# Dilated attention phase: longer lag for the value matmuls and output drain, with a new order of work in the scalar and vector loops

A Trainium2 kernel in raw Bass, reviewed for correctness before it was run.

## The reference

~~~python
import math
import jax, jax.numpy as jnp
from jax import lax
import numpy as np
D_MODEL = 1024
BATCH = 1
SEQ = 2048
DEPTH = 1
HEAD_DIM = 64
N_HEADS_A = 8
N_HEADS_B = 8
WIDTH_A = N_HEADS_A * HEAD_DIM
WIDTH_B = N_HEADS_B * HEAD_DIM
MIX_WIDTH = WIDTH_A + WIDTH_B
IN_SIZES = (WIDTH_A, WIDTH_A, WIDTH_A, WIDTH_B, WIDTH_B, WIDTH_B, MIX_WIDTH)
IN_COLS = sum(IN_SIZES)
DILATED_CONFIGS = ((128, 1), (512, 4), (2048, 16))
BLK = 128
N_BUCKETS = 32
MAX_DISTANCE = 2048
LN_EPS = 1e-5
DEEPNORM_ALPHA = (2.0 * DEPTH) ** 0.25
DEEPNORM_BETA = (8.0 * DEPTH) ** -0.25
kernel_name = "hybrid_dilated_stickbreaking_deepnorm"
def layer_norm(x, g, b):
    xf = x.astype(jnp.float32)
    mu = jnp.mean(xf, axis=-1, keepdims=True)
    var = jnp.mean(jnp.square(xf - mu), axis=-1, keepdims=True)
    y = (xf - mu) * lax.rsqrt(var + LN_EPS) * g.astype(jnp.float32) + b.astype(jnp.float32)
    return y.astype(x.dtype)
def t5_bucket(dist):
    max_exact = N_BUCKETS // 2
    n = np.maximum(dist, 1).astype(np.float32)
    large = max_exact + (np.log(n / max_exact) / math.log(MAX_DISTANCE / max_exact)
                         * (N_BUCKETS - max_exact)).astype(np.int32)
    large = np.minimum(large, N_BUCKETS - 1)
    return np.where(dist < max_exact, dist, large).astype(np.int32)
def dilated_branch(q, k, v, rel_bias, window, dil):
    b, t, h, dh = q.shape
    wc = window // dil
    tc = t // dil
    nb = -(-tc // BLK)
    pad = nb * BLK - tc
    def fold(a):
        a = a.reshape(b, tc, dil, h, dh).transpose(0, 2, 1, 3, 4)
        a = jnp.pad(a, ((0, 0), (0, 0), (0, pad), (0, 0), (0, 0)))
        return a.reshape(b, dil, nb, BLK, h, dh)
    def with_prev(a):
        prev = jnp.pad(a[:, :, :-1], ((0, 0), (0, 0), (1, 0), (0, 0), (0, 0), (0, 0)))
        return jnp.concatenate([prev, a], axis=3)
    def unfold(a):
        trailing = a.shape[4:]
        a = a.reshape((b, dil, nb * BLK) + trailing)[:, :, :tc]
        return jnp.swapaxes(a, 1, 2).reshape((b, t) + trailing)
    qf = fold(q)
    kf = with_prev(fold(k))
    vf = with_prev(fold(v))
    i = np.arange(BLK)[:, None]
    j = np.arange(2 * BLK)[None, :]
    delta = BLK + i - j
    band = (delta >= 0) & (delta <= wc)
    valid = band[None] & ((np.arange(nb)[:, None, None] > 0) | (j[None] >= BLK))
    bucket = t5_bucket(np.clip(delta, 0, wc) * dil)
    bias = jnp.transpose(rel_bias[bucket], (2, 0, 1)).astype(jnp.float32)
    s = jnp.einsum('brnqhd,brnkhd->brnhqk', qf, kf).astype(jnp.float32) / math.sqrt(dh) + bias
    s = jnp.where(valid[:, None], s, -jnp.inf)
    m = jnp.max(s, axis=-1, keepdims=True)
    p = jnp.exp(s - m)
    den = jnp.sum(p, axis=-1)
    o = jnp.einsum('brnhqk,brnkhd->brnqhd', p.astype(v.dtype), vf).astype(jnp.float32)
    o = o / jnp.swapaxes(den, -1, -2)[..., None]
    lse = jnp.swapaxes(m[..., 0] + jnp.log(den), -1, -2)
    return unfold(o), unfold(lse)
def dilated_mixture(q, k, v, rel_bias):
    outs, lses = [], []
    for window, dil in DILATED_CONFIGS:
        o, lse = dilated_branch(q, k, v, rel_bias, window, dil)
        outs.append(o)
        lses.append(lse)
    w = jax.nn.softmax(jnp.stack(lses, axis=0), axis=0)
    y = jnp.sum(w[..., None] * jnp.stack(outs, axis=0), axis=0)
    return y.astype(q.dtype)
def stick_breaking(q, k, v):
    b, t, h, dh = q.shape
    nb = t // BLK
    qb = q.reshape(b, nb, BLK, h, dh).transpose(1, 0, 2, 3, 4)
    starts = jnp.arange(nb, dtype=jnp.int32) * BLK
    kpos = jnp.arange(t, dtype=jnp.int32)
    scale = 1.0 / math.sqrt(dh)
    def one_block(args):
        qblk, start = args
        z = jnp.einsum('bqhd,bkhd->bhqk', qblk, k).astype(jnp.float32) * scale
        qpos = start + jnp.arange(BLK, dtype=jnp.int32)
        causal = kpos[None, :] < qpos[:, None]
        log_beta = jax.nn.log_sigmoid(z)
        log1m = jnp.where(causal, jax.nn.log_sigmoid(-z), 0.0)
        after = lax.cumsum(log1m, axis=3, reverse=True) - log1m
        a = jnp.where(causal, jnp.exp(log_beta + after), 0.0)
        return jnp.einsum('bhqk,bkhd->bqhd', a.astype(v.dtype), v)
    out = lax.map(one_block, (qb, starts))
    return out.transpose(1, 0, 2, 3, 4).reshape(b, t, h, dh)
def setup_inputs(seed: int = 0) -> dict:
    key = jax.random.key(seed)
    ks = jax.random.split(key, 10)
    x = jax.random.normal(ks[0], (BATCH, SEQ, D_MODEL), jnp.float32)
    ln0_g = 1.0 + 0.02 * jax.random.normal(ks[1], (D_MODEL,), jnp.float32)
    ln0_b = 0.02 * jax.random.normal(ks[2], (D_MODEL,), jnp.float32)
    col_scale = np.ones((IN_COLS,), np.float32)
    offs = np.concatenate([[0], np.cumsum(IN_SIZES)])
    col_scale[offs[2]:offs[3]] = DEEPNORM_BETA
    col_scale[offs[5]:offs[6]] = DEEPNORM_BETA
    w_in = (jax.random.normal(ks[3], (DEPTH, D_MODEL, IN_COLS), jnp.float32)
            * (D_MODEL ** -0.5) * jnp.asarray(col_scale))
    w_out = (jax.random.normal(ks[4], (DEPTH, MIX_WIDTH, D_MODEL), jnp.float32)
             * (MIX_WIDTH ** -0.5) * DEEPNORM_BETA)
    b_out = 0.02 * jax.random.normal(ks[5], (DEPTH, D_MODEL), jnp.float32)
    ln_g = 1.0 + 0.02 * jax.random.normal(ks[6], (DEPTH, D_MODEL), jnp.float32)
    ln_b = 0.02 * jax.random.normal(ks[7], (DEPTH, D_MODEL), jnp.float32)
    rel_bias = 0.5 * jax.random.normal(ks[8], (N_BUCKETS, N_HEADS_A), jnp.float32)
    return {"x": x, "ln0_g": ln0_g, "ln0_b": ln0_b, "w_in": w_in, "w_out": w_out,
            "b_out": b_out, "ln_g": ln_g, "ln_b": ln_b, "rel_bias": rel_bias}
def reference(x, ln0_g, ln0_b, w_in, w_out, b_out, ln_g, ln_b, rel_bias):
    b, t, _ = x.shape
    split_at = [int(s) for s in np.cumsum(IN_SIZES)[:-1]]
    h = layer_norm(x, ln0_g, ln0_b)
    for l in range(DEPTH):
        proj = jnp.einsum('btd,dc->btc', h, w_in[l])
        qa, ka, va, qb, kb, vb, gate = jnp.split(proj, split_at, axis=-1)
        heads_a = lambda a: a.reshape(b, t, N_HEADS_A, HEAD_DIM)
        heads_b = lambda a: a.reshape(b, t, N_HEADS_B, HEAD_DIM)
        ya = dilated_mixture(heads_a(qa), heads_a(ka), heads_a(va), rel_bias).reshape(b, t, WIDTH_A)
        yb = stick_breaking(heads_b(qb), heads_b(kb), heads_b(vb)).reshape(b, t, WIDTH_B)
        y = jnp.concatenate([ya, yb], axis=-1) * jax.nn.silu(gate)
        out = jnp.einsum('btc,cd->btd', y, w_out[l]) + b_out[l]
        h = layer_norm(DEEPNORM_ALPHA * h + out, ln_g[l], ln_b[l])
    return h
_drawn_inputs = setup_inputs
def setup_inputs(seed=0):
    import zlib
    import numpy as np
    out = dict(_drawn_inputs(seed))
    spreads = {}
    factors = {'ln0_b': 2.73, 'b_out': 3.228, 'ln_g': 2.74, 'ln_b': 2.868, 'rel_bias': 8.0}
    for name, (base, spread) in spreads.items():
        noise = np.random.default_rng([zlib.crc32(name.encode()), seed]).standard_normal(out[name].shape)
        drawn = base * np.exp(spread * noise) if base else spread * noise
        out[name] = __import__('jax').numpy.asarray(drawn.astype(out[name].dtype))
    for name, factor in factors.items():
        out[name] = (out[name] * factor).astype(out[name].dtype)
    return out
~~~

## The kernel before

This version passed the check below.

Parts that the change does not touch are left out, as marked.

~~~python
from contextlib import ExitStack
import numpy as np
import concourse.bass as bass
from concourse import mybir
F32 = mybir.dt.float32
F32R = mybir.dt.float32r
ALU = mybir.AluOpType
ACT = mybir.ActivationFunctionType
T = 2048
D = 1024
DH = 64
HEADS = 8
WIDTH = HEADS * DH
IN_COLS = 6 * WIDTH + 2 * WIDTH
GATE_COL = 6 * WIDTH
P = 128
KD = D // P
TB = T // P
CH = 512
NCH = T // CH
QB = CH // P
DILATIONS = (1, 4, 16)
BAND = 128
N_BUCKETS = 32
MAX_DISTANCE = 2048
TOE = 3 * P
MASKED = -1e30
EPS = 1e-5
ALPHA = 2.0 ** 0.25
SCALE = DH ** -0.5
ROW = DH + 2
# ... lines 32 to 63 left out
class Memory:
    def __init__(self, nc, stack):
        self.nc, self.stack = nc, stack
    def sb(self, name, shape, dtype=F32):
        return self.stack.enter_context(self.nc.sbuf_tensor(name, shape, dtype))
    def ps(self, name, shape=(P, CH)):
        return self.stack.enter_context(self.nc.psum_tensor(name, list(shape), F32))
# ... lines 71 to 76 left out
    def sem(self, name):
        return self.stack.enter_context(self.nc.semaphore(name))
def norm_phase(nc, x, ln_g, ln_b, rel_bias, onehot, toe, ident, mv, rstd, h_hi, h_lo):
    GROUPS = TB // QB
    STEPS = GROUPS * KD
    X_SLOTS, XH_SLOTS, FULL_SLOTS, T_SLOTS = 4, 8, 3, 4
    DVE_HIGH = [g * KD + k for g in range(GROUPS) for k in ((1, 3, 5, 7) if g == GROUPS - 1 else ())]
    POOL_LOW = [g * KD + k for g in range(GROUPS) for k in (() if g == GROUPS - 1 else (6,))]
    ACT_HIGH = [step for step in range(STEPS) if step not in DVE_HIGH]
    DVE_LOW = [step for step in range(STEPS) if step not in POOL_LOW]
    def count(step, steps):
        return sum(s <= step for s in steps)
    with ExitStack() as stack:
# ... lines 90 to 110 left out
        def wait_high(eng, step):
            if step in DVE_HIGH:
                eng.wait_ge(dve_high_done, count(step, DVE_HIGH))
            else:
                eng.wait_ge(act_high_done, count(step, ACT_HIGH))
        def low_part(eng, step, done):
            g, k = divmod(step, KD)
            wait_high(eng, step)
# ... lines 119 to 133 left out
        def _(pool):
# ... lines 135 to 150 left out
            for g in range(GROUPS + 1):
# ... lines 152 to 156 left out
                for step in before:
                    low_part(pool, step, pool_low_done)
                    pool.wait_ge(pool_low_done, count(step, POOL_LOW))
        @block.vector
        def _(dve):
# ... lines 162 to 175 left out
            def parts(step):
# ... lines 177 to 181 left out
                if step not in POOL_LOW:
                    low_part(dve, step, dve_low_done)
            for g in range(GROUPS + 1):
                for k in range(KD):
# ... lines 186 to 239 left out
SEGMENTS = (("qk", 0, 0, 8), ("qk", 3 * WIDTH, 2 * WIDTH, 8), ("gate", GATE_COL, 0, 8),
            ("va", 2 * WIDTH, 0, 4), ("vb", 5 * WIDTH, 0, 4))
W_TILES = sum(s[3] for s in SEGMENTS)
# ... lines 243 to 247 left out
def projection_phase(nc, w_tiles, toe, toe_d, qk_hi_d, qk_lo_d, gate_d, va_d, vb_d, ident, h_hi, h_lo):
    TILES = 2
    STEPS = TILES * NCH
    V_TILES = 24
    with ExitStack() as stack:
# ... lines 253 to 391 left out
        def _(dve):
# ... lines 393 to 395 left out
            def split_weights(slot, n):
# ... lines 397 to 400 left out
                dve.tensor_tensor(w_lo[slot][:], w_raw[slot][:], w_hi[slot][:].bitcast(F32),
                                  ALU.subtract).then_inc(w_split, 1)
            def low_part(base, it, s):
                j, ch = divmod(s, NCH)
                cols = slice(ch * CH, (ch + 1) * CH)
# ... lines 406 to 409 left out
            for kind, row, turns, before in segments():
                base = before * NCH
                def turn(it):
                    for s in range(STEPS):
# ... lines 414 to 428 left out
                        else:
# ... lines 430 to 432 left out
                            if kind == "va" and s >= 1:
                                low_part(base, it, s - 1)
                        if ch == 0 and not (kind == "vb" and it == turns - 1 and j == TILES - 1):
                            split_weights(1 - j, before + at(it, TILES, j + 1))
                    if kind == "va":
                        low_part(base, it, STEPS - 1)
                if kind == "vb":
                    for it in range(turns):
# ... lines 441 to 444 left out
class HeadTiles:
    QK_LOADS = 5
# ... lines 447 to 465 left out
def stick_phase(nc, heads, qk_hi_d, qk_lo_d, gate_d, vb_d, toe_d, selector, mask, ident, y_d):
    TURN_HEADS = 2
    TURNS = HEADS // TURN_HEADS
    UNITS = [(par, g, c) for par in range(TURN_HEADS) for g in range(NCH) for c in range(g, -1, -1)]
    STEPS = len(UNITS) * QB
    GROUPS = TURN_HEADS * NCH
    W_SLOTS = 16
    TRANSPOSE_LAG, HIGH_LAG, LOW_LAG, VALUES_LAG = 7, 8, 8, 11
    Q_ROW, K_ROW = 2 * WIDTH, 3 * WIDTH
    with ExitStack() as stack:
# ... lines 476 to 485 left out
        W = m.ring("W", W_SLOTS, [P, CH])
# ... lines 487 to 507 left out
        QK, V, REST = HeadTiles.QK_LOADS, 3, HeadTiles.QK_LOADS + 1
# ... lines 509 to 660 left out
        def _(act):
# ... lines 662 to 671 left out
            def high_part(it, u, j):
# ... lines 673 to 677 left out
                act.activation(WT_hi[n % 4][:, cols], t_ps[n % 4][:, cols], ACT.Copy).then_inc(hi_done, 1)
            def copy_low(it, u):
                par, g, c = UNITS[u]
                n = group_index(par, g)
# ... lines 682 to 684 left out
            with act.Fori(0, TURNS) as it:
                for s in range(STEPS + VALUES_LAG + 2):
                    if 0 <= s - HIGH_LAG < STEPS:
                        high_part(it, (s - HIGH_LAG) // QB, (s - HIGH_LAG) % QB)
                    if s < STEPS:
                        survive(it, s // QB, s % QB)
                    u, i = divmod(s - VALUES_LAG - 1, QB)
                    if u >= 0 and i == QB - 1 and UNITS[u][2] == 0:
                        copy_low(it, u)
        @block.vector
        def _(dve):
            dve.sem_inc(scan_done, 4)
            dve.sem_inc(lo_done, 4)
            dve.sem_inc(sum_done, 2)
            def scan(it, u, i):
                par, g, c = UNITS[u]
                n = turn_index(u) + i
                width = keys(i, g, c)
                dve.wait_ge(w_done, 2 + at(it, STEPS, n + 1))
                dve.wait_ge(t_done, at(it, STEPS, turn_index(u) + QB))
                if c == g:
                    first = 1.0
                    above = ones_above[:, CH - width:CH]
                else:
                    dve.wait_ge(scan_done, 4 + at(it, STEPS, n - QB + 1))
                    first = W[(n - QB) % W_SLOTS][:, 0:1]
                    above = zeros[:, 0:width]
                dve.tensor_tensor_scan(W[n % W_SLOTS][:, 0:width][:, ::-1], w[n % 4][:, 0:width][:, ::-1],
                                       above[:, ::-1], first, ALU.mult, ALU.max).then_inc(scan_done, 1)
            def low_part(it, u, j):
                par, g, c = UNITS[u]
                n = turn_index(u) + j
                cols = slice(first_block(j, g, c) * P, CH)
                dve.wait_ge(hi_done, at(it, STEPS, n + 1))
                dve.wait_ge(av_done, at(it, STEPS, n + 1))
                dve.tensor_tensor(WT_lo[n % 4][:, cols], t_ps[n % 4][:, cols],
                                  WT_hi[n % 4][:, cols].bitcast(F32), ALU.subtract).then_inc(lo_done, 1)
            def add_halves(it, u):
                par, g, c = UNITS[u]
                n = group_index(par, g)
                dve.wait_ge(low_copied, 2 + at(it, GROUPS, n + 1))
                dve.wait_ge(y_done, at(it, GROUPS, n + 1))
                dve.tensor_tensor(y_sum[n % 2][:], o_ps[g % 2][0:DH, :], o_low[n % 2][:],
                                  ALU.add).then_inc(sum_done, 1)
            dve.memset(q_lo0[0][DH:P, :].bitcast(F32), 0.0).then_inc(zeros_set, 1)
            dve.wait_ge(sel_loaded, 16)
            dve.tensor_copy(sel[:], sel_f[:]).then_inc(sel_done, 1)
            dve.wait_ge(mask_loaded, 16)
            dve.wait_ge(pool_zeros_set, 1)
            with dve.Fori(0, TURNS) as it:
                for s in range(STEPS + VALUES_LAG + 2):
                    if s < STEPS:
                        scan(it, s // QB, s % QB)
                    if 0 <= s - LOW_LAG < STEPS:
                        low_part(it, (s - LOW_LAG) // QB, (s - LOW_LAG) % QB)
                    u, i = divmod(s - VALUES_LAG - 1, QB)
                    if u >= 0 and i == QB - 1 and UNITS[u][2] == 0:
                        add_halves(it, u)
def dilated_phase(nc, heads, qk_hi_d, qk_lo_d, gate_d, va_d, toe_d, ident, y_d):
    TURN_HEADS = 2
    PAIRS = HEADS // TURN_HEADS
    NTILE = TB
    ORDER = (2, 1, 0)
    def tiles_of(c):
        per = TB // DILATIONS[c]
        return [(r * per + n, r, n) for r in range(DILATIONS[c]) for n in range(per)]
    def make_bunches():
        out = []
        for c in ORDER:
            tiles, size = tiles_of(c), (4 if c == 2 else 2)
            for a in range(0, NTILE, size):
                col, bunch = 0, []
                for idx, r, n in tiles[a:a + size]:
                    nk = 1 if n == 0 else 2
                    bunch.append((c, idx, r, n, nk, col))
                    col += nk * P
                out.append((bunch, col))
        return out
    BUNCHES = make_bunches()
    NB = len(BUNCHES)
    STEPS = TURN_HEADS * NB
    OBANKS = 3 * NTILE // 4
    def bank_of(c, idx):
        return ORDER.index(c) * (NTILE // 4) + idx // 4
    LAG_T, LAG_H, LAG_L, LAG_V, LAG_O = 2, 2, 2, 3, 4
    WEIGH_AT, PAIR_AT = 2, 11
    SCORE_SLOTS, PART_SLOTS = 4, 4
    BANKS_AFTER = [[bank for bank in range(OBANKS)
                    if bank in [bank_of(t[0], t[1]) for t in bunch if t[1] % 4 == 3]] for bunch, _ in BUNCHES]
    with ExitStack() as stack:
        m = Memory(nc, stack)
        k_both, q_hi2, q_lo0, bias = heads.k_both, heads.q_hi2, heads.q_lo0, heads.bias
        v = [m.ring(f"va{c}_", 2, [P, TB, 2 * DH], F32R) for c in range(3)]
        neg_s = m.ring("neg_s", SCORE_SLOTS, [P, CH])
        prob = m.ring("prob", SCORE_SLOTS, [P, CH])
        PT_hi = m.ring("PT_hi", PART_SLOTS, [P, CH], F32R)
        PT_lo = m.ring("PT_lo", PART_SLOTS, [P, CH], F32R)
        o_low = m.ring("oa_low", 2, [P, 4, DH])
        rows = m.ring("rows", 2, [P, 3, NTILE, ROW])
        moved = m.sb("moved", [P, 2, NTILE, ROW])
        neg_m = m.sb("neg_m", [P, NTILE])
        diff = m.sb("diff", [P, 3, NTILE])
        weight = m.sb("weight", [P, 3, NTILE])
        den = m.sb("den", [P, 3, NTILE])
        factor = m.sb("factor", [P, 3, NTILE])
        y_pos = m.sb("y_pos", [P, TB, P])
        term = m.sb("term", [P, TB, DH])
        gate = m.sb("gate_a", [P, T])
        y_out = m.ring("ya_out", 2, [P, CH])
        s_ps, t_ps = m.banks("s_ps", 2), m.banks("pt_ps", 2)
        o_ps, y_ps = m.banks("oa_ps", 2), m.banks("y_ps", 2)
        move_d = [[nc.dram_tensor(f"move{c}{i}_d", [T, ROW], F32) for i in range(2)] for c in (1, 2)]
        qk_loaded, bias_loaded = heads.qk_loaded, heads.bias_loaded
        v_loaded = [m.sems(f"va{c}_loaded", 2) for c in range(3)]
        gate_loaded = m.sem("gate_a_loaded")
        s_done, min_done, exp_done = m.sem("s_done"), m.sem("min_done"), m.sem("exp_done")
        pt_done, hi_done, lo_done = m.sem("pt_done"), m.sem("pt_hi_done"), m.sem("pt_lo_done")
        pv_done, low_copied, rows_done = m.sem("pv_done"), m.sem("oa_low_copied"), m.sem("rows_done")
        rows_moved, rows_back = m.sem("rows_moved"), m.sem("rows_back")
        passed = m.sem("a_passed")
        small, diff_done, weigh_done = m.sem("small_step"), m.sem("diff_done"), m.sem("weigh_done")
        exp_small = m.sem("exp_small")
        pool_step, merged = m.sem("pool_step"), m.sem("merged")
        last_step, last_merged = m.sem("last_step"), m.sem("last_merged")
        y_done, gated = m.sem("y_transposed"), m.sem("gated")
        y_stored = m.sems("a_y_stored", 2)
        V_LOADS = (2, 4, 2)
        MOVES = 5
        SMALL = 6
        block = stack.enter_context(nc.Block())
        @block.sync
        def _(sp):
            def load_values(head, par):
                src = va_d[bass.ds(head, 1), :, :, :].rearrange("o t a d -> (o t) (a d)")
                for r in (0, 8):
                    sp.dma_start(v[2][par][:, r:r + 8, :].bitcast(F32),
                                 src.rearrange("(p r) x -> p r x", r=16)[:, r:r + 8, :]) \
                        .then_inc(v_loaded[2][par], 16)
                for r in range(4):
                    sp.dma_start(v[1][par][:, 4 * r:4 * r + 4, :].bitcast(F32),
                                 src.rearrange("(n p r) x -> r p n x", p=P, r=4)[r]) \
                        .then_inc(v_loaded[1][par], 16)
                for p in (0, DH):
                    sp.dma_start(v[0][par][p:p + DH].bitcast(F32),
                                 src.rearrange("(n p) x -> p n x", p=P)[p:p + DH]) \
                        .then_inc(v_loaded[0][par], 16)
            def finish(pair):
                for ch in range(NCH):
                    sp.wait_ge(gated, 2 + at(pair, NCH, ch + 1))
                    sp.dma_start(y_d[bass.ds(pair * P, P), ch * CH:(ch + 1) * CH],
                                 y_out[ch % 2][:]).then_inc(y_stored[ch % 2], 16)
            def load_gate(pair):
                sp.dma_start(gate[:], gate_d[bass.ds(pair * P, P), :]).then_inc(gate_loaded, 16)
            def move(it, par):
                h = at(it, 2, par)
                sp.wait_ge(rows_done, 2 + at(it, 2 * OBANKS, par * OBANKS + bank_of(2, NTILE - 1) + 1))
                sp.dma_start(move_d[1][par][:, :].rearrange("(p r) x -> p r x", r=DILATIONS[2]),
                             rows[par][:, 2, :, :]).then_inc(rows_moved, 16)
                sp.wait_ge(rows_done, 2 + at(it, 2 * OBANKS, par * OBANKS + bank_of(1, NTILE - 1) + 1))
                out = move_d[0][par][:, :].rearrange("(n p r) x -> r p n x", p=P, r=DILATIONS[1])
                for r in range(DILATIONS[1]):
                    sp.dma_start(out[r], rows[par][:, 1, 4 * r:4 * r + 4, :]).then_inc(rows_moved, 16)
                sp.wait_ge(merged, h + 1)
                sp.wait_ge(rows_moved, h * (16 * MOVES) + 16 * MOVES)
                for c in (1, 2):
                    sp.dma_start(moved[:, c - 1, :, :],
# ... lines 851 to 872 left out
        def _(pe):
# ... lines 874 to 876 left out
            def scores(it, b):
                par, bunch = b // NB, BUNCHES[b % NB][0]
                if b % NB == 0:
                    pe.wait_ge(qk_loaded[par], at(it, 16 * HeadTiles.QK_LOADS, 16 * HeadTiles.QK_LOADS))
                pe.wait_ge(min_done, at(it, STEPS, b + 1))
# ... lines 882 to 886 left out
                    k = slice(k0, k0 + d * (nk * P - 1) + 1, d)
                    out = s_ps[b % 2][:, col:col + nk * P]
                    pe.matmul(out, q_hi2[par][:, q], k_both[par][:, k], start=True, stop=False)
                    last = pe.matmul(out, q_lo0[par][:, q], k_both[par][:, k], start=False, stop=True)
                last.then_inc(s_done, 1)
            def transpose_weights(it, b):
                width = BUNCHES[b % NB][1]
                pe.wait_ge(exp_done, SCORE_SLOTS + at(it, STEPS, b + 1))
                pe.wait_ge(lo_done, at(it, STEPS, b + 1))
                for col in range(0, width, P):
                    last = pe.transpose(t_ps[b % 2][:, col:col + P], prob[b % SCORE_SLOTS][:, col:col + P], ident[:])
                last.then_inc(pt_done, 1)
            def values(it, b):
                par, bunch = b // NB, BUNCHES[b % NB][0]
                pe.wait_ge(lo_done, 2 + at(it, STEPS, b + 1))
                for c, idx, r, n, nk, col in bunch:
                    bank = par * OBANKS + bank_of(c, idx)
                    if idx == 0:
                        pe.wait_ge(v_loaded[c][par], at(it, 16 * V_LOADS[c], 16 * V_LOADS[c]))
                    if idx % 4 == 0:
                        pe.wait_ge(rows_done, at(it, 2 * OBANKS, bank + 1))
                    out = o_ps[bank % 2][:, (idx % 4) * P:(idx % 4 + 1) * P]
                    for kb in range(nk):
                        w = slice(col + kb * P, col + (kb + 1) * P)
                        vk = v[c][par][:, idx - nk + 1 + kb, :]
                        pe.matmul(out, PT_hi[b % PART_SLOTS][:, w], vk, start=(kb == 0), stop=False)
                        last = pe.matmul(out, PT_lo[b % PART_SLOTS][:, w], vk, start=False, stop=(kb == nk - 1))
                last.then_inc(pv_done, 1)
            def transpose_pair(pair, last_pair=False):
                pe.wait_ge(merged, 1 + at(pair, 2, 1 if last_pair else 2))
                for ch in range(NCH):
                    if last_pair:
                        pe.wait_ge(last_merged, ch + 1)
                    pe.wait_ge(gated, at(pair, NCH, ch + 1))
                    for j in range(4):
                        last = pe.transpose(y_ps[ch % 2][:, j * P:(j + 1) * P],
                                            y_pos[:, ch * 4 + j, :], ident[:])
                    last.then_inc(y_done, 1)
            def turn(it, pair_before):
                for s in range(STEPS + LAG_V):
                    if s < STEPS:
                        scores(it, s)
                    if 0 <= s - LAG_T < STEPS:
                        transpose_weights(it, s - LAG_T)
                    if s >= LAG_V:
                        values(it, s - LAG_V)
                    if s == PAIR_AT and pair_before is not None:
                        transpose_pair(pair_before)
            turn(0, None)
            with pe.Fori(1, PAIRS) as it:
                turn(it, it - 1)
            transpose_pair(PAIRS - 1, last_pair=True)
        @block.scalar
        def _(act):
            act.sem_inc(exp_done, SCORE_SLOTS)
            act.sem_inc(low_copied, 2)
            def weights(it, b):
                par, bunch = b // NB, BUNCHES[b % NB][0]
                act.wait_ge(min_done, 2 + at(it, STEPS, b + 1))
                act.wait_ge(pt_done, at(it, STEPS, b + 1))
                for c, idx, r, n, nk, col in bunch:
                    last = act.activation(prob[b % SCORE_SLOTS][:, col:col + nk * P], neg_s[b % SCORE_SLOTS][:, col:col + nk * P],
                                          ACT.Exp, scale=-1.0, bias=rows[par][:, c, idx, DH:DH + 1],
                                          accum_out=rows[par][:, c, idx, DH + 1:DH + 2])
                last.then_inc(exp_done, 1)
            def high_part(it, b):
                width = BUNCHES[b % NB][1]
                act.wait_ge(pt_done, SCORE_SLOTS + at(it, STEPS, b + 1))
                act.wait_ge(pv_done, at(it, STEPS, b + 1))
                act.activation(PT_hi[b % PART_SLOTS][:, 0:width], t_ps[b % 2][:, 0:width], ACT.Copy).then_inc(hi_done, 1)
            def copy_low(it, par, bank, b):
                n = par * OBANKS + bank
                act.wait_ge(pv_done, PART_SLOTS + at(it, STEPS, b + 1))
                act.wait_ge(rows_done, at(it, 2 * OBANKS, n + 1))
                src = o_ps[n % 2][:].rearrange("p (i a d) -> p i a d", i=4, a=2)
                act.activation(o_low[n % 2][:], src[:, :, 1, :], ACT.Copy).then_inc(low_copied, 1)
            def exp_weights(it, par):
                act.wait_ge(diff_done, at(it, 2, par + 1))
                act.activation(weight[:], diff[:], ACT.Exp).then_inc(exp_small, 1)
            def turn(it, before):
                for s in range(STEPS + LAG_O + 1):
                    if 0 <= s - LAG_H < STEPS:
                        high_part(it, s - LAG_H)
                    if s < STEPS:
                        weights(it, s)
                    b = s - LAG_O
                    if 0 <= b < STEPS:
                        for bank in BANKS_AFTER[b % NB]:
                            copy_low(it, b // NB, bank, b)
                    if s == WEIGH_AT + NB:
                        exp_weights(it, 0)
                    if s == WEIGH_AT and before is not None:
                        exp_weights(before, 1)
            turn(0, None)
            with act.Fori(1, PAIRS) as it:
                turn(it, it - 1)
            exp_weights(PAIRS - 1, 1)
        @block.vector
        def _(dve):
            dve.sem_inc(min_done, 2)
            dve.sem_inc(lo_done, 2)
            dve.sem_inc(rows_done, 2)
            dve.sem_inc(gated, 2)
            def minima(it, b):
                par, bunch = b // NB, BUNCHES[b % NB][0]
                if b % NB == 0:
                    dve.wait_ge(bias_loaded[par], at(it, 48, 48))
                    if not (isinstance(it, int) and it == 0):
                        dve.wait_ge(merged, 1 + at(it, 2, par - 1))
                dve.wait_ge(s_done, at(it, STEPS, b + 1))
                dve.wait_ge(exp_done, at(it, STEPS, b + 1))
                dve.sem_inc(passed, 1)
                for c, idx, r, n, nk, col in bunch:
                    last = dve.tensor_tensor_reduce(
                        out=neg_s[b % SCORE_SLOTS][:, col:col + nk * P], in0=s_ps[b % 2][:, col:col + nk * P],
                        in1=bias[par][:, c, (2 - nk) * P:2 * P], scale=-SCALE, scalar=3e38,
                        op0=ALU.add, op1=ALU.min, accum_out=rows[par][:, c, idx, DH:DH + 1])
                last.then_inc(min_done, 1)
            def low_part(it, b):
                width = BUNCHES[b % NB][1]
                dve.wait_ge(hi_done, at(it, STEPS, b + 1))
                dve.wait_ge(pv_done, at(it, STEPS, b + 1))
                dve.tensor_tensor(PT_lo[b % PART_SLOTS][:, 0:width], t_ps[b % 2][:, 0:width],
                                  PT_hi[b % PART_SLOTS][:, 0:width].bitcast(F32), ALU.subtract).then_inc(lo_done, 1)
            def add_halves(it, par, bank, b):
                n = par * OBANKS + bank
                dve.wait_ge(low_copied, 2 + at(it, 2 * OBANKS, n + 1))
                src = o_ps[n % 2][:].rearrange("p (i a d) -> p i a d", i=4, a=2)
                c, quad = ORDER[bank // 4], bank % 4
                dve.tensor_tensor(rows[par][:, c, 4 * quad:4 * quad + 4, 0:DH], src[:, :, 0, :],
                                  o_low[n % 2][:], ALU.add).then_inc(rows_done, 1)
            def stat(par, c, k):
                t = rows[par][:, 0, :, :] if c == 0 else moved[:, c - 1, :, :]
                return t[:, :, DH + k]
            def step(ins, it, par, k):
                ins.then_inc(small, 1)
                dve.wait_ge(small, at(it, 2 * SMALL, par * SMALL + k))
            def weigh_maxima(it, par):
                dve.wait_ge(rows_back, at(it, 64, par * 32 + 32))
                step(dve.tensor_tensor(neg_m[:], stat(par, 0, 0), stat(par, 1, 0), ALU.min), it, par, 1)
                step(dve.tensor_tensor(neg_m[:], neg_m[:], stat(par, 2, 0), ALU.min), it, par, 2)
                for c in range(3):
                    last = dve.tensor_tensor(diff[:, c, :], neg_m[:], stat(par, c, 0), ALU.subtract)
                last.then_inc(diff_done, 1)
            def weigh_sums(it, par):
                dve.wait_ge(exp_small, at(it, 2, par + 1))
                for c in range(3):
                    last = dve.tensor_tensor(den[:, c, :], weight[:, c, :], stat(par, c, 1), ALU.mult)
                step(last, it, par, 3)
                step(dve.tensor_tensor(neg_m[:], den[:, 0, :], den[:, 1, :], ALU.add), it, par, 4)
                step(dve.tensor_tensor(neg_m[:], neg_m[:], den[:, 2, :], ALU.add), it, par, 5)
                step(dve.reciprocal(den[:, 0, :], neg_m[:]), it, par, 6)
                dve.wait_ge(merged, at(it, 2, par + 1))
                dve.tensor_tensor(factor[:], weight[:], den[:, 0, :].unsqueeze(1).broadcast_to([P, 3, NTILE]),
                                  ALU.mult).then_inc(weigh_done, 1)
            def apply_gate(pair, ch):
                if ch == 0:
                    dve.wait_ge(gate_loaded, at(pair, 16, 16))
                dve.wait_ge(y_done, NCH + at(pair, NCH, ch + 1))
                dve.wait_ge(y_stored[ch % 2], at(pair, 16 * NCH // 2, 16 * (ch // 2 + 1)))
                dve.tensor_tensor(y_out[ch % 2][:], y_ps[ch % 2][:], gate[:, ch * CH:(ch + 1) * CH],
                                  ALU.mult).then_inc(gated, 1)
            def merge_last(ch):
                tiles = slice(4 * ch, 4 * ch + 4)
                out, part = y_pos[:, tiles, DH:P], term[:, tiles, :]
                if ch == 0:
                    dve.wait_ge(merged, 2 * PAIRS)
                    dve.wait_ge(weigh_done, 2 * PAIRS)
                for c in range(3):
                    src = rows[1][:, 0, tiles, 0:DH] if c == 0 else moved[:, c - 1, tiles, 0:DH]
                    share = factor[:, c, tiles].unsqueeze(2).broadcast_to([P, 4, DH])
                    dve.tensor_tensor(out if c == 0 else part, src, share, ALU.mult).then_inc(last_step, 1)
                    if c > 0:
                        dve.wait_ge(last_step, 4 * ch + 2 * c)
                        last = dve.tensor_tensor(out, out, part, ALU.add)
                        if c == 1:
                            last.then_inc(last_step, 1)
                            dve.wait_ge(last_step, 4 * ch + 3)
                        else:
                            last.then_inc(last_merged, 1)
            def turn(it, before):
                for s in range(STEPS + LAG_O + 1):
                    if s < STEPS:
                        minima(it, s)
                    if 0 <= s - LAG_L < STEPS:
                        low_part(it, s - LAG_L)
                    b = s - LAG_O
                    if 0 <= b < STEPS:
                        for bank in BANKS_AFTER[b % NB]:
                            add_halves(it, b // NB, bank, b)
                    if s == WEIGH_AT + NB:
                        weigh_maxima(it, 0)
                    if s == WEIGH_AT and before is not None:
                        weigh_maxima(before, 1)
                    if s == WEIGH_AT + 1 + NB:
                        weigh_sums(it, 0)
                    if s == WEIGH_AT + 1 and before is not None:
                        weigh_sums(before, 1)
                    if s == PAIR_AT and before is not None:
                        for ch in range(NCH):
                            apply_gate(before, ch)
            turn(0, None)
            with dve.Fori(1, PAIRS) as it:
                turn(it, it - 1)
            weigh_maxima(PAIRS - 1, 1)
            weigh_sums(PAIRS - 1, 1)
            for ch in range(NCH):
                merge_last(ch)
                if ch > 0:
                    apply_gate(PAIRS - 1, ch - 1)
            apply_gate(PAIRS - 1, NCH - 1)
        @block.gpsimd
        def _(pool):
            def merge(it, par):
                h = at(it, 2, par)
                pool.wait_ge(weigh_done, h + 1)
                if par == 0:
                    pool.wait_ge(y_done, at(it, NCH, NCH))
                out = y_pos[:, :, par * DH:(par + 1) * DH]
                for c in range(3):
                    src = rows[par][:, 0, :, 0:DH] if c == 0 else moved[:, c - 1, :, 0:DH]
                    share = factor[:, c, :].unsqueeze(2).broadcast_to([P, TB, DH])
                    if c == 0:
                        pool.tensor_tensor(out, src, share, ALU.mult).then_inc(pool_step, 1)
                    else:
                        pool.tensor_tensor(term[:], src, share, ALU.mult).then_inc(pool_step, 1)
                        pool.wait_ge(pool_step, h * 4 + 2 * c)
                        last = pool.tensor_tensor(out, out, term[:], ALU.add)
                        if c == 1:
                            last.then_inc(pool_step, 1)
                            pool.wait_ge(pool_step, h * 4 + 3)
                        else:
                            last.then_inc(merged, 1)
            pool.sem_inc(merged, 1)
            with pool.Fori(0, PAIRS - 1) as it:
                merge(it, 0)
                merge(it, 1)
            merge(PAIRS - 1, 0)
def output_phase(nc, x, mv_all, rstd_all, y_d, w_out, ln0_g, ln0_b, b_out, ln_g, ln_b, out):
    TURN_TILES = 2
    W_SLOTS = 8
    TURNS = TB // TURN_TILES
    HALVES = D // CH
    STEPS = TURN_TILES * HALVES
    with ExitStack() as stack:
        m = Memory(nc, stack)
        wo_raw = m.ring("wo_raw", W_SLOTS, [P, D])
        wo_hi = m.sb("wo_hi", [P, KD, D], F32R)
        wo_lo = m.sb("wo_lo", [P, KD, D], F32R)
        y_sb = m.ring("y_sb", 2, [P, KD, P])
        y_hi = m.ring("y_hi", 2, [P, KD, P], F32R)
        y_lo = m.ring("y_lo", 2, [P, KD, P], F32R)
        x_sb = m.ring("x4_", 2, [P, D])
        xh = m.ring("xh4_", 2, [P, D])
        base = m.ring("base", 2, [P, D])
        u = m.ring("u", 2, [P, D])
        res = m.ring("res", 2, [P, D])
        g_res, b_res = m.sb("g_res", [P, D]), m.sb("b_res", [P, D])
        b_out_row = m.sb("b_out_row", [P, D])
        g_row, b_row = m.sb("g_row", [P, D]), m.sb("b_row", [P, D])
        stats = m.ring("stats4_", 2, [P, 12])
        mv = m.ring("mv4_", 2, [P, 2])
        rstd = m.ring("rstd4_", 2, [P, 1])
        neg_half = m.sb("neg_half4", [P, 1])
        acc = m.banks("out_ps", STEPS)
        wo_loaded = m.sems("wo_loaded", W_SLOTS)
        y_loaded, x_loaded = m.sems("y4_loaded", 2), m.sems("x4_loaded", 2)
        res_rows_loaded, out_rows_loaded = m.sem("res_rows_loaded"), m.sem("out_rows_loaded")
        rows_scaled, rows_ready, neg_half_set = m.sem("rows_scaled"), m.sem("rows_ready"), m.sem("neg_half4_set")
        wo_hi_done, wo_split = m.sem("wo_hi_done"), m.sem("wo_split")
        y_hi_done, y_split = m.sem("y_hi_done"), m.sem("y_split")
        xh_ready = m.sem("xh4_ready")
# ... lines 1159 to 1338 left out
def build(nc, x, ln0_g, ln0_b, w_tiles, w_out, b_out, ln_g, ln_b, rel_bias, onehot, selector, mask, out):
    toe_d = nc.dram_tensor("toe_d", [3, HEADS, P, TOE], F32)
    qk_hi_d = nc.dram_tensor("qk_hi_d", [4 * WIDTH, T], F32)
    qk_lo_d = nc.dram_tensor("qk_lo_d", [4 * WIDTH, T], F32)
    gate_d = nc.dram_tensor("gate_d", [2 * WIDTH, T], F32)
    va_d = nc.dram_tensor("va_d", [HEADS, T, 2, DH], F32)
    vb_d = nc.dram_tensor("vb_d", [T + 1, WIDTH], F32)
    y_d = nc.dram_tensor("y_d", [2 * WIDTH, T], F32)
    with ExitStack() as stack:
        ident = stack.enter_context(nc.sbuf_tensor("ident", [P, P], F32))
        mv = stack.enter_context(nc.sbuf_tensor("mv", [P, TB, 2], F32))
        rstd = stack.enter_context(nc.sbuf_tensor("rstd", [P, TB], F32))
        with ExitStack() as front:
            toe = front.enter_context(nc.sbuf_tensor("toe", [HEADS, 3, TOE], F32))
            h_hi = front.enter_context(nc.sbuf_tensor("h_hi", [P, KD, T], F32R))
            h_lo = front.enter_context(nc.sbuf_tensor("h_lo", [P, KD, T], F32R))
# ... lines 1355 to 1366 left out
def kernel(x, ln0_g, ln0_b, w_in, w_out, b_out, ln_g, ln_b, rel_bias):
# ... lines 1368 to 1380 left out
    args = [nc.dram_tensor(name, a.shape, mybir.dt.from_np(a.dtype), kind="ExternalInput").ap()
            for name, a in arrays.items()]
    out = nc.dram_tensor("out_dram", (T, D), F32, kind="ExternalOutput").ap()
# ... lines 1384 to 1387 left out
~~~

## The change

The dilated phase is a hand-scheduled software pipeline in which each engine runs scores, minima, exponentials, transposes, value matmuls and output drain at fixed lags. The change gives the value matmuls and the evacuation of their banks one more step of slack (`LAG_V` 4, `LAG_O` 5), so the tensor engine waits less for the low parts of the transposed weights. The scalar engine now copies a finished output bank before its high part and exponentials. The vector engine adds the two halves before its low part, so output banks are freed earlier within a step.

~~~diff
--- before.py
+++ after.py
@@ -765,9 +765,9 @@
     STEPS = TURN_HEADS * NB
     OBANKS = 3 * NTILE // 4
     def bank_of(c, idx):
         return ORDER.index(c) * (NTILE // 4) + idx // 4
-    LAG_T, LAG_H, LAG_L, LAG_V, LAG_O = 2, 2, 2, 3, 4
+    LAG_T, LAG_H, LAG_L, LAG_V, LAG_O = 2, 2, 2, 4, 5
     WEIGH_AT, PAIR_AT = 2, 11
     SCORE_SLOTS, PART_SLOTS = 4, 4
     BANKS_AFTER = [[bank for bank in range(OBANKS)
                     if bank in [bank_of(t[0], t[1]) for t in bunch if t[1] % 4 == 3]] for bunch, _ in BUNCHES]
@@ -964,16 +964,16 @@
                 act.wait_ge(diff_done, at(it, 2, par + 1))
                 act.activation(weight[:], diff[:], ACT.Exp).then_inc(exp_small, 1)
             def turn(it, before):
                 for s in range(STEPS + LAG_O + 1):
+                    b = s - LAG_O
+                    if 0 <= b < STEPS:
+                        for bank in BANKS_AFTER[b % NB]:
+                            copy_low(it, b // NB, bank, b)
                     if 0 <= s - LAG_H < STEPS:
                         high_part(it, s - LAG_H)
                     if s < STEPS:
                         weights(it, s)
-                    b = s - LAG_O
-                    if 0 <= b < STEPS:
-                        for bank in BANKS_AFTER[b % NB]:
-                            copy_low(it, b // NB, bank, b)
                     if s == WEIGH_AT + NB:
                         exp_weights(it, 0)
                     if s == WEIGH_AT and before is not None:
                         exp_weights(before, 1)
@@ -1067,14 +1067,14 @@
             def turn(it, before):
                 for s in range(STEPS + LAG_O + 1):
                     if s < STEPS:
                         minima(it, s)
-                    if 0 <= s - LAG_L < STEPS:
-                        low_part(it, s - LAG_L)
                     b = s - LAG_O
                     if 0 <= b < STEPS:
                         for bank in BANKS_AFTER[b % NB]:
                             add_halves(it, b // NB, bank, b)
+                    if 0 <= s - LAG_L < STEPS:
+                        low_part(it, s - LAG_L)
                     if s == WEIGH_AT + NB:
                         weigh_maxima(it, 0)
                     if s == WEIGH_AT and before is not None:
                         weigh_maxima(before, 1)
~~~

## The check

The check is the build for the chip, then a run in the instruction-level simulator with its race detector on. The run must end, and the outputs must be finite and agree with the reference within bounds. The ways it can end:

A. it passes
B. a data race: two accesses to the same memory (SBUF, PSUM or DRAM) that nothing orders, a PSUM bank conflict among them
C. a semaphore race: a wait that different increments can meet, or an increment or clear that is not ordered with a wait and can change what the wait sees
D. deadlock or hang: instructions wait on each other for ever, whether the build finds the cycle, the simulator stops, or the run times out
E. NaN or inf turns up in an output or on the way
F. wrong values: finite, but they differ from the reference by more than the check allows
G. a read of memory that was never written or still holds another tile's data, or an access out of bounds
H. the build refuses the kernel: no space, an operand or instruction that the hardware rules do not allow, or a check of the builder such as low-precision accumulation
I. the chip stops the program with an error

## The review, before the run

Numbers: `NB` = 20 bunches per head, `STEPS` = 40, `OBANKS` = 12. For one head, `BANKS_AFTER` closes banks 0–3 at bunches 0–3, banks 4–7 at 5, 7, 9, 11, and banks 8–11 at 13, 15, 17, 19. Banks 8–11 hold dilation 1, which is `rows[par][:, 0, ...]`.

**Deadlock.** At step s:
- PE runs scores(s), transpose(s-2), values(s-4).
- ACT runs copy_low(s-5), high(s-2), weights(s).
- DVE runs minima(s), add_halves(s-5), low(s-2).

values(s-4) needs low(s-4) from DVE step s-2, and bank n-2 from DVE step s-1 or earlier. copy_low(s-5) needs values(s-5) from PE step s-1. high(s-2) needs values(s-6). No cycle appears. The tails also fit: PE ends at s = 43 with values(39), and DVE drains bunch 39 at s = 44 of 46 steps.

**Slots.** These are safe:
- `PT_hi` and `PT_lo` have four slots, and their writers wait on `pv_done >= b+1` with an evident initial credit of 4, so values(b-4) is done.
- `t_ps` is freed by `lo_done`, and `prob` by `pt_done`.
- `o_ps` is reused only after `rows_done` shows add_halves of bank n-2. ACT and DVE do not read one bank together, because add_halves waits on `low_copied`.
- `o_low` is guarded by `rows_done` in `copy_low`.

Semaphore totals per turn are unchanged. Shapes, dtypes and arithmetic do not change.

**Hand-off to the pool merge.** `merge(it, par)` waits for `weigh_done >= h+1`, and for par 0 also for an old `y_done` value. It then reads `rows[par][:, 0, :, 0:DH]`, all 16 tiles. It does not wait on `rows_done`. Its only protection for dilation 1 is that DVE issued the last `add_halves` before the `factor` multiply that raises `weigh_done`.

For par 0, `weigh_sums(it, 0)` runs at `s == WEIGH_AT + 1 + NB` = 23. Bank 11 closes at bunch 19:
- Before: 19 + 4 = 23. In that step `add_halves` stood ahead of `weigh_sums`, so the order held with no margin.
- After: 19 + 5 = 24. `weigh_done` is raised in step 23, and tiles 12–15 of `rows[0][:, 0, ...]` are written in step 24, after minima(24).

Other waits do not close this gap. `rows_back` depends on `move`, which waits only for banks 3 and 7 (`bank_of(2, NTILE - 1)`, `bank_of(1, NTILE - 1)`). `exp_small` covers the sums, not the output halves. The wait on `merged` in `weigh_sums` concerns the previous merge. For pair 0 the pool's `y_done` wait appears to be met by an initial credit.

DVE's `add_halves` waits only on `low_copied`, so neither side orders the other. The pool read and the DVE write of `rows[0][:, 0, 12:16, 0:DH]` overlap in bytes. The Trainium skill's page "Trainium Architecture — The Big Picture" says engines synchronise only through semaphores. This recurs in every turn, including `merge(PAIRS - 1, 0)`.

Par 1 is safe: its bank 11 drains at s = 44, and its weighing happens at steps 2 and 3 of the next turn or after the loop.

**Which symptom comes first.** The pool multiply can start while DVE is still in minima(24), so it would read old or unwritten bytes. In the first pair such a read is of memory that was never written or, since earlier phases probably filled it, still holds another tile's data. The race detector should name the unordered pair.

**Secondary doubt.** `passed` is raised in `minima`; whether SP lines not shown wait on it is open. At minima(b), PE order now proves only values(b-5), where it used to prove values(b-4). A tight fixed threshold there would be another data race.

Least trusted place: `WEIGH_AT = 2` left unchanged against `LAG_O = 5`. Moving the sums one step later, or a pool wait on `rows_done`, would restore the order.

A 3%, B 86%, C 1%, D 2%, E 3%, F 2%, G 2%, H 0.5%, I 0.5%.

Forecast: B.

## The result

The version failed with a data race.

~~~text
RaceCondition: Single-core race (core 0)
WRITE(rows0) without proper synchronization with prior op READ(rows0) which is Pool instruction #123, but this WRITE is only synchronized with Pool instructions through #122.
Prior Instruction I-10177 :  PL TensorTensor wait:S[y_transposed]>=R[Pool_tmp_10174] out=[dt.float32@y_pos_set:[[2048, 128], [128, 16], [1, 64]]] in=[dt.float32@rows0_set:[[3168, 128], [66, 16], [1, 64]], dt.float32@factor_set:[[48, 128], [1, 16], [0, 64]]] op=AluOpType.mult  update:S[pool_step]++1
Current Instruction I-9285 : DVE TensorTensor wait:S[oa_low_copied]>=14 out=[dt.float32@rows0_set+792:[[3168, 128], [66, 4], [1, 64]]] in=[dt.float32@oa_ps1_set:[[512, 128], [128, 4], [1, 64]], dt.float32@oa_low1_set:[[256, 128], [1, 256]]] op=AluOpType.add  update:S[rows_done]++1
~~~

## The repair

A later version passed the same check. Against the failing version:

~~~diff
--- before.py
+++ after.py
@@ -761,19 +761,20 @@
                 out.append((bunch, col))
         return out
     BUNCHES = make_bunches()
     NB = len(BUNCHES)
     STEPS = TURN_HEADS * NB
     OBANKS = 3 * NTILE // 4
     def bank_of(c, idx):
         return ORDER.index(c) * (NTILE // 4) + idx // 4
     LAG_T, LAG_H, LAG_L, LAG_V, LAG_O = 2, 2, 2, 4, 5
-    WEIGH_AT, PAIR_AT = 2, 11
+    WEIGH_AT, PAIR_AT = 4, 13
+    assert WEIGH_AT + 1 >= LAG_O
     SCORE_SLOTS, PART_SLOTS = 4, 4
     BANKS_AFTER = [[bank for bank in range(OBANKS)
                     if bank in [bank_of(t[0], t[1]) for t in bunch if t[1] % 4 == 3]] for bunch, _ in BUNCHES]
     with ExitStack() as stack:
         m = Memory(nc, stack)
         k_both, q_hi2, q_lo0, bias = heads.k_both, heads.q_hi2, heads.q_lo0, heads.bias
         v = [m.ring(f"va{c}_", 2, [P, TB, 2 * DH], F32R) for c in range(3)]
         neg_s = m.ring("neg_s", SCORE_SLOTS, [P, CH])
         prob = m.ring("prob", SCORE_SLOTS, [P, CH])
~~~

## Why

The fault is the change `LAG_T, LAG_H, LAG_L, LAG_V, LAG_O = 2, 2, 2, 4, 5` next to an unchanged `WEIGH_AT = 2`. The drain of the output banks moved one step later. The signal that releases the pool engine did not move.

`merge(it, par)` on the pool engine starts after `pool.wait_ge(weigh_done, h + 1)` and, for par 0, a wait on `y_done`. It then reads all 16 tiles of `rows[par][:, 0, :, 0:DH]`. It never waits on `rows_done`. What protects dilation 1 is only vector program order: the last `add_halves` of the head must be issued before the `factor` multiply that raises `weigh_done`.

For par 0 there are 4 + 8 + 8 = 20 bunches, and bank 11, the last of dilation 1, closes at bunch 19. `weigh_sums(it, 0)` runs at `s == WEIGH_AT + 1 + NB`, which is step 23. With `LAG_O` 4 the drain fell in step 23, ahead of `weigh_sums` in the loop body. With `LAG_O` 5 it falls in step 24, behind it.

The message matches.
- The write is at offset 792 = 12 × 66, four tiles of 64 columns: tiles 12–15 of dilation 1 in `rows0`.
- Its wait, `S[oa_low_copied]>=14`, equals `2 + n + 1` with n = 11. The value is a constant, so the instruction belongs to `turn(0, None)`.
- The read is the c == 0 multiply of `merge(it, 0)`: it reads 16 tiles of `rows0`, writes `y_pos` and raises `pool_step`. Its register wait places it in the pool's loop. It is trip 0, because trip 1 needs `weigh_done` at 3, which the vector engine raises only after `turn(0)` has ended.
- The read is listed as the prior operation, so in the simulated order the merge took the tiles before they were written.

The other changed lines are not the cause. Copying the low half first on ACT, and adding halves before the low part on DVE, reorder work inside a step. They cannot carry step 24 in front of step 23, and the repair keeps them. `LAG_V` alone does not move the drain either.

In the repair, `WEIGH_AT` 4 is the cure. `weigh_sums(it, 0)` moves to step 25, after the drain in step 24, and `weigh_done` again stands for a finished `rows`. This restores the order and does not merely silence the check.

By counting, the need is `NB - 1 + LAG_O <= WEIGH_AT + 1 + NB`, that is `LAG_O <= WEIGH_AT + 2`, since `add_halves` comes first within a step. `WEIGH_AT = 3` would therefore meet this count (not run).

The new `assert WEIGH_AT + 1 >= LAG_O` changes no instruction. It is one step stricter than the need, and the earlier passing pair 2 and 4 would fail it. Its use is against later edits.

`PAIR_AT` 13 keeps the distance between the merge of a pair and its transposes. `transpose_pair` and `apply_gate` are guarded by `merged` and `y_done`, so this appears to be timing only (not run separately).

A pool wait on `rows_done` would also order the pair without relying on step constants (not run).

The run stopped at the first report. It does not show whether the outputs would have come out finite, nor the same race in later pairs, though the code gives those pairs the same order.

## On a chip

It could do harm: the pool merge can use stale dilation-1 outputs for tiles 12–15 of the even heads, giving wrong results with nothing in the code to raise an error. This rests on the code, which has no semaphore between the two accesses, and on the Trainium skill's page "Trainium Architecture — The Big Picture", which says engines run in parallel and are ordered only by semaphores. How often the chip would lose the race is not shown.

## The review in hindsight

The review was right, in letter and in place. The deciding step was to ask what `merge` waits for, and not to stop at whether the output banks were safe: "It does not wait on `rows_done`. Its only protection for dilation 1 is that DVE issued the last `add_halves` before the `factor` multiply that raises `weigh_done`."

It then put numbers on both sides, 19 + 4 = 23 before and 19 + 5 = 24 after, against `weigh_sums` at 23. It named the bytes, `rows[0][:, 0, 12:16, 0:DH]`, which the message confirms through offset 792. It also closed the side routes: `rows_back` covers only the banks up to 7, and `exp_small` covers the sums. One of its two proposed cures, weighing later, is the direction the repair took.

The secondary doubt about `passed` did not prove out. Its arithmetic is correct, since `minima(b)` now implies only values(b-5), but the repaired version keeps `LAG_V` 4, changes no line on `passed`, and passes.

## What to carry to other kernels

When a pipeline lag grows, list every consumer that is ordered only by program order on the producing engine, and recompute the step of the producer's last write against the step that raises the consumer's semaphore. A semaphore raised by a different, later instruction protects a buffer only while that instruction stays behind the write. An order that holds within a single step has no margin, so tie the two constants with an assert or let the consumer wait on the producer's own semaphore.
